# A change to a kernel

A Trainium2 kernel in Tile. Each change is traced through the code before it is run; then its result is given, and at the end why.

## The inputs

From the reference program:

~~~python
D_MODEL = 1024
BATCH = 1
SEQ = 1024
DEPTH = 1
ATTN_HEADS = 8
ATTN_HEAD_DIM = 64
ATTN_WIDTH = ATTN_HEADS * ATTN_HEAD_DIM
DILATED_PATTERNS = ((128, 1), (512, 4), (2048, 16))
ATTN_BLOCK = 128
N_BUCKETS = 32
MAX_DISTANCE = 2048
NEG_INF = -1e30
HGRN_HEADS = 8
HGRN_KEY_DIM = 128
HGRN_VAL_DIM = 128
HGRN_FDIM = HGRN_HEADS * HGRN_KEY_DIM
HGRN_WIDTH = HGRN_HEADS * HGRN_VAL_DIM
HGRN_CHUNK = 64
IN_WIDTH = 4 * ATTN_WIDTH + 2 * HGRN_FDIM + 2 * HGRN_WIDTH + 2 * D_MODEL
EPS = 1e-6
kernel_name = "hybrid_dilated_attn_hgrn2_gated_merge"
_drawn_inputs = setup_inputs
def setup_inputs(seed: int = 0) -> dict:
    key = jax.random.key(seed)
    ks = jax.random.split(key, 13)
    D = D_MODEL
    nrm = lambda k, shape, fan_in: jax.random.normal(k, shape, jnp.float32) * fan_in ** -0.5
    return {
        "x": jax.random.normal(ks[0], (BATCH, SEQ, D), jnp.float32),
        "c": jax.random.normal(ks[1], (BATCH, D), jnp.float32),
        "w_ada": nrm(ks[2], (DEPTH, D, 3 * D), D),
        "b_ada": 0.02 * jax.random.normal(ks[3], (DEPTH, 3 * D), jnp.float32),
        "norm_g": 1.0 + 0.05 * jax.random.normal(ks[4], (DEPTH, D), jnp.float32),
        "w_in": nrm(ks[5], (DEPTH, D, IN_WIDTH), D),
        "hgrn_onorm_g": 1.0 + 0.05 * jax.random.normal(ks[6], (DEPTH, HGRN_VAL_DIM), jnp.float32),
        "w_branch_a": nrm(ks[7], (DEPTH, ATTN_WIDTH, D), ATTN_WIDTH),
        "w_branch_b": nrm(ks[8], (DEPTH, HGRN_WIDTH, D), HGRN_WIDTH),
        "w_out": nrm(ks[9], (DEPTH, D, D), D),
        "rel_bias": 0.5 * jax.random.normal(ks[10], (N_BUCKETS, ATTN_HEADS), jnp.float32),
        "hgrn_lb": 0.5 * jax.random.normal(ks[11], (DEPTH + 1, HGRN_FDIM), jnp.float32),
        "final_g": 1.0 + 0.05 * jax.random.normal(ks[12], (D,), jnp.float32),
    }
def setup_inputs(seed=0):
    import zlib
    import numpy as np
    out = dict(_drawn_inputs(seed))
    spreads = {}
    factors = {'b_ada': 3.341, 'norm_g': 2.793, 'hgrn_onorm_g': 3.719, 'hgrn_lb': 5.468}
    for name, (base, spread) in spreads.items():
        noise = np.random.default_rng([zlib.crc32(name.encode()), seed]).standard_normal(out[name].shape)
        drawn = base * np.exp(spread * noise) if base else spread * noise
        out[name] = __import__('jax').numpy.asarray(drawn.astype(out[name].dtype))
    for name, factor in factors.items():
        out[name] = (out[name] * factor).astype(out[name].dtype)
    return out
~~~

## The kernel

This version passes the check below. Parts that the changes do not touch are left out, as marked.

~~~python
import math
from contextlib import ExitStack
import numpy as np
import concourse.bass as bass
import concourse.tile as tile
from concourse import mybir
from concourse._compat import with_exitstack
F32 = mybir.dt.float32
F32R = mybir.dt.float32r
BF16 = mybir.dt.bfloat16
I32 = mybir.dt.int32
AF = mybir.ActivationFunctionType
ALU = mybir.AluOpType
PSUM = bass.MemoryType.PSUM
DRAM = bass.MemoryType.DRAM
P = 128
S = 1024
D = 1024
KT = D // P
NH = 8
E = 64
AW = NH * E
NHB = 8
N_BUCKETS = 32
MAX_DISTANCE = 2048
PATTERNS = ((128, 1), (512, 4), (2048, 16))
NEG = -1e30
EPS = 1e-6
TOEP = 1152
LEVELS = (1, 2, 4, 8, 16)
C_C, C_G, C_B, C_LB, C_ON, C_W = 0, 8, 16, 40, 56, 64
K_ID, K_M, K_W = 0, 128, 128 + 32 * 6
def _consts():
# ... lines 34 to 36 left out
    half = N_BUCKETS // 2
# ... lines 38 to 42 left out
    for window, dilation in PATTERNS:
        count += (delta >= 0) & (delta <= window) & (delta % dilation == 0)
    logc = np.where(count > 0, np.log(np.maximum(count, 1)), NEG).astype(np.float32)[None]
    p = np.arange(P)[:, None] % 32
    t = np.arange(32)[None]
    masks = [p == t]
    for h in LEVELS:
        masks.append(((p // h) % 2 == 0) & (t // h == p // h + 1))
    k = np.zeros((P, K_W), np.float32)
    k[:, K_ID:K_ID + P] = np.eye(P)
    k[:, K_M:] = np.concatenate(masks, axis=1)
    return k, onehot, logc
STEP = 0.66
ATT_W = 13.0
N_GB = 3
N_GA0 = 1
class Stream:
    def __init__(self, kit):
        self.kit, self.specs, self.keys = kit, [], {}
        self.loaded = self.split = self.at = 0
        self.cur = None
        self.raws, self.parts = {}, {}
    def add(self, spec, key=None):
        self.specs.append(spec)
        if key is not None:
            self.keys[key] = len(self.specs)
    def ahead(self, at):
        while self.loaded < min(len(self.specs), at + 3):
            self.raws[self.loaded] = self.kit.load(self.specs[self.loaded])
            self.loaded += 1
        while self.split < min(len(self.specs), at + 2):
            self.parts[self.split] = self.kit.split(self.specs[self.split], self.raws.pop(self.split))
            self.split += 1
    def step(self):
# ... lines 77 to 89 left out
        return True
    def need(self, key):
        while self.at < self.keys[key]:
            self.step()
    def drain(self):
        while self.step():
            pass
class Filler:
    def __init__(self, stream):
        self.stream, self.owed, self.scale, self.limit = stream, 0.0, 1.0, 0
    def __call__(self, us):
        self.owed += us * self.scale
        while self.owed >= STEP and self.stream.at < self.limit:
            self.owed -= STEP
            self.stream.step()
class Spec:
    def __init__(self, src, a, b, run, mul=None, dst=None, keep=False):
        self.src, self.a, self.b, self.run, self.mul, self.dst, self.keep = src, a, b, run, mul, dst, keep
@with_exitstack
def hybrid_layer(ctx: ExitStack, tc: tile.TileContext, x, w_ada, b_ada, w_in, w_branch_a, w_branch_b, w_out,
                 rel_bias, final_g, smalls, consts, onehot, logc, out, tap=None):
    nc = tc.nc
    ctx.enter_context(tc.manual_schedule(engines={mybir.EngineType.PE}))
    cpool = ctx.enter_context(tc.tile_pool(name="cpool", bufs=1))
    wpool = ctx.enter_context(tc.tile_pool(name="wpool", bufs=3))
    dram = ctx.enter_context(tc.tile_pool(name="dram", bufs=1, space=DRAM))
    hctx = ctx.enter_context(ExitStack())
    hpool = hctx.enter_context(tc.tile_pool(name="hpool", bufs=1))
    sm = cpool.tile([P, C_W], F32, name="sm")
    kc = cpool.tile([P, K_W], F32, name="kc")
    ones = cpool.tile([P, P], F32, name="ones")
    nc.sync.dma_start(sm, smalls)
    nc.scalar.dma_start(kc, consts)
    nc.gpsimd.memset(ones, 1.0)
    ident = kc[:, K_ID:K_ID + P]
    hTh = hpool.tile([P, KT, S], F32R, name="hTh")
    hTl = hpool.tile([P, KT, S], F32R, name="hTl")
    toep_d = dram.tile([NH, TOEP], F32, name="toep_d")
    oa_d = dram.tile([4, P, S], F32, name="oa_d")
    ga_d = dram.tile([KT, P, S], F32, name="ga_d")
    gb_d = dram.tile([KT, P, S], F32, name="gb_d")
    ya_d = dram.tile([KT, P, S], F32, name="ya_d")
    kp = lambda w: w.rearrange("(k p) n -> p k n", p=P)
    w_in_k, wba_k, wbb_k = kp(w_in), kp(w_branch_a), kp(w_branch_b)
    def sub(out_, a, hi):
        nc.vector.tensor_tensor(out_, a, hi.bitcast(F32), ALU.subtract)
    class Kit:
        @staticmethod
        def load(spec):
            raw = wpool.tile([P, spec.a, spec.b], F32, name="w_raw")
            nc.sync.dma_start(raw, spec.src)
            return raw
        @staticmethod
        def split(spec, raw):
            if spec.mul is not None:
                nc.vector.tensor_tensor(raw[:, 0], raw[:, 0], spec.mul(), ALU.mult)
            if spec.dst is None:
                hi = wpool.tile([P, spec.a, spec.b], F32R, name="w_hi")
                lo = wpool.tile([P, spec.a, spec.b], F32R, name="w_lo")
            else:
                hi, lo = spec.dst()
            nc.scalar.copy(hi, raw)
            sub(lo, raw, hi)
            return hi, lo
    stream = Stream(Kit)
    fill = Filler(stream)
    def mm3(ps, ah, al, bh, bl, start, stop):
        nc.tensor.matmul(ps, ah, bh, start=start, stop=False)
        nc.tensor.matmul(ps, ah, bl, start=False, stop=False)
        nc.tensor.matmul(ps, al, bh, start=False, stop=stop)
    def add_T(pool, src, col, evac, key=None, a=KT, rhs=None, tag="pp"):
        idx = len(stream.specs)
        def run(parts):
            hi, lo = parts[idx]
            bh, bl = (hTh, hTl) if rhs is None else rhs
            ev = evac()
            for th in range(2):
                ps = pool().tile([P, 512], F32, name=tag)
                sl = slice(512 * th, 512 * th + 512)
                for k in range(a):
                    mm3(ps, hi[:, k], lo[:, k], bh[:, k, sl], bl[:, k, sl], k == 0, k == a - 1)
                    if k == a - 1:
                        ev(ps, th)
                    yield
        stream.add(Spec(src[:, :, col:col + P], a, P, run), key)
    def add_N(pool, src, col, evac, key=None, tag="pp"):
        idx = len(stream.specs)
        def run0(parts):
            return iter(())
        def run(parts):
            ev = evac()
            for tt in range(0, 8, 2):
                ps = pool().tile([P, 2, 256], F32, name=tag)
                for t in range(2):
                    ts = slice(P * (tt + t), P * (tt + t) + P)
                    for k in range(KT):
                        hi, lo = parts[idx + k // 4]
                        mm3(ps[:, t], hTh[:, k, ts], hTl[:, k, ts], hi[:, k % 4], lo[:, k % 4], k == 0, k == KT - 1)
                        if k == KT - 1 and t == 1:
                            ev(ps, tt)
                        if k % 2 == 1:
                            yield
            parts.pop(idx)
        stream.add(Spec(src[:, 0:4, col:col + 256], 4, 256, run0, keep=True))
        stream.add(Spec(src[:, 4:8, col:col + 256], 4, 256, run), key)
    QA, KA, VA, ZA = 0, AW, 2 * AW, 3 * AW
    QB, FB, IB, ZB = 4 * AW, 4 * AW + D, 4 * AW + 2 * D, 4 * AW + 3 * D
    GA, GB = 4 * AW + 4 * D, 4 * AW + 5 * D
    pkx = ExitStack()
    packs, pools = {}, {}
    def evac_q(pair):
        qs = [pools["pk"].tile([P, S], F32R, name="qp") for _ in range(2)]
        for hh in range(2):
            packs[2 * pair + hh] = [qs[hh], None, None]
        def evac(ps, th):
            sl = slice(512 * th, 512 * th + 512)
            for hh in range(2):
                src = ps[E * hh:E * hh + E]
                nc.scalar.mul(qs[hh][0:E, sl], src, E ** -0.5)
                nc.vector.scalar_tensor_tensor(qs[hh][E:P, sl], src, E ** -0.5, qs[hh][0:E, sl].bitcast(F32),
                                               ALU.mult, ALU.subtract)
        return evac
    def evac_k(pair):
        k1 = [pools["pk"].tile([P, S], F32R, name="k1") for _ in range(2)]
        k2 = [pools["pk"].tile([P, S], F32R, name="k2") for _ in range(2)]
        for hh in range(2):
            packs[2 * pair + hh][1:] = [k1[hh], k2[hh]]
        def evac(ps, th):
            sl = slice(512 * th, 512 * th + 512)
            for hh in range(2):
                src = ps[E * hh:E * hh + E]
                for o in (0, E):
                    nc.scalar.copy(k1[hh][o:o + E, sl], src)
                for o in (0, E):
                    sub(k2[hh][o:o + E, sl], src, k1[hh][0:E, sl])
        return evac
    def evac_raw(dst):
        def evac(ps, th):
            g = pools["pk"].tile([P, 512], F32, name="gst", bufs=2)
            nc.scalar.copy(g, ps)
            nc.sync.dma_start(dst[:, 512 * th:512 * th + 512], g)
        return evac
    def evac_v(quad):
        vq = vqs[quad] = pools["ap1"].tile([P, 8, 4, P], F32R, name="vq")
        def evac(ps, tt):
            src = ps.rearrange("p t (h e) -> p t h e", h=4)
            for t in range(2):
                nc.scalar.copy(vq[:, tt + t, :, 0:E], src[:, t])
                sub(vq[:, tt + t, :, E:2 * E], src[:, t], vq[:, tt + t, :, 0:E])
        return evac
# ... lines 240 to 262 left out
    with ExitStack() as st:
        px = st.enter_context(tc.tile_pool(name="ps_x", bufs=1, space=PSUM))
        pm = st.enter_context(tc.tile_pool(name="ps_main", bufs=1, space=PSUM))
        with ExitStack() as sb:
            sp = sb.enter_context(tc.tile_pool(name="start", bufs=1, side="right"))
            sp2 = sb.enter_context(tc.tile_pool(name="start2", bufs=2, side="right"))
            sc = sp.tile([P, KT], F32, name="sc")
            nc.scalar.activation(sc, sm[:, C_C:C_C + KT], AF.Sigmoid)
            nc.vector.tensor_tensor(sc, sc, sm[:, C_C:C_C + KT], ALU.mult)
            b1 = sp.tile([P, KT], F32, name="b1")
            nc.vector.tensor_scalar(b1, sm[:, C_B + KT:C_B + 2 * KT], 1.0, None, ALU.add)
            half = sp.tile([P, 1], F32, name="half")
            nc.gpsimd.memset(half, -0.5)
            w_ada_k = kp(w_ada)
            def load_wa(j):
                wa = sp2.tile([P, KT, 2, P], F32, name="wa", bufs=4)
                nc.sync.dma_start(wa[:, :, 0, :], w_ada_k[:, :, D + j * P:D + (j + 1) * P])
                nc.sync.dma_start(wa[:, :, 1, :], w_ada_k[:, :, j * P:(j + 1) * P])
                return wa
            def accumulate(wa):
                accs = [sp2.tile([P, 2 * P], F32, name=f"acc{n}") for n in range(2)]
                for k in range(KT):
                    wk, acc = wa[:, k].rearrange("p a b -> p (a b)"), accs[k % 2]
                    if k < 2:
                        nc.scalar.mul(acc, wk, sc[:, k:k + 1])
                    else:
                        nc.vector.scalar_tensor_tensor(acc, wk, sc[:, k:k + 1], acc, ALU.mult, ALU.add)
                nc.vector.tensor_tensor(accs[0], accs[0], accs[1], ALU.add)
                return accs[0]
            def modulation(j, acc):
                pmod = px.tile([P, 2], F32, name="pmod")
                for a in range(2):
                    nc.tensor.matmul(pmod[:, a:a + 1], acc[:, a * P:(a + 1) * P], ones[:, 0:1], start=True, stop=True)
                mod = sp2.tile([P, 2], F32, name="mod")
                nc.vector.scalar_tensor_tensor(mod[:, 0:1], pmod[:, 0:1], b1[:, j:j + 1], sm[:, C_G + j:C_G + j + 1],
                                               ALU.add, ALU.mult)
                nc.vector.tensor_tensor(mod[:, 1:2], pmod[:, 1:2], sm[:, C_B + j:C_B + j + 1], ALU.add)
                return mod
            xs = []
            ss = sp.tile([P, 8], F32, name="ss")
            rs = sp.tile([P, 8], F32, name="rs")
            xt0 = sp.tile([P, KT, 512], F32, name="xt0")
            first = [Spec(w_in_k[:, :, c:c + P], KT, P, None) for c in (GA, QA, KA)]
            raws, units, was = [], [], {}
            def load_x(t):
                xt = sp.tile([P, D], F32, name=f"x{t}")
                nc.sync.dma_start(xt, x[t * P:(t + 1) * P, :])
                xs.append(xt)
            def norm_x(t):
                junk = sp2.tile([P, D], BF16, name="junk")
                nc.scalar.activation(junk, xs[t], AF.Square, accum_out=ss[:, t:t + 1])
                nc.vector.tensor_scalar(rs[:, t:t + 1], ss[:, t:t + 1], 1.0 / D, EPS, ALU.mult, ALU.add)
                nc.gpsimd.tensor_tensor(rs[:, t:t + 1], rs[:, t:t + 1], half, ALU.pow)
                nc.vector.tensor_scalar(xs[t], xs[t], rs[:, t:t + 1], None, ALU.mult)
            def split_first(u):
                hi = wpool.tile([P, KT, P], F32R, name="w_hi")
                lo = wpool.tile([P, KT, P], F32R, name="w_lo")
                nc.scalar.copy(hi, raws[u])
                nc.gpsimd.tensor_tensor(lo, raws[u], hi.bitcast(F32), ALU.subtract)
                units.append((hi, lo))
# ... lines 323 to 333 left out
            def turn_x(j, th, name):
                pt = (px if name == "pxt" else pm).tile([P, 512], F32, name=name)
                for t in range(4):
                    nc.tensor.transpose(pt[:, t * P:(t + 1) * P], xs[4 * th + t][:, j * P:(j + 1) * P], ident)
                return pt
            def make_h(j, th, src, mod):
                sl = slice(512 * th, 512 * th + 512)
                hj = sp2.tile([P, 512], F32, name="hj", bufs=3)
                nc.scalar.activation(hj, src, AF.Identity, bias=mod[:, 1:2], scale=mod[:, 0:1])
                nc.scalar.copy(hTh[:, j, sl], hj)
                sub(hTl[:, j, sl], hj, hTh[:, j, sl])
            def first_products(j, ths, us=(0, 1, 2)):
                for u, th in ((u, th) for th in ths for u in us):
                    hi, lo = units[u]
                    sl = slice(512 * th, 512 * th + 512)
                    mm3(main[u, th], hi[:, j], lo[:, j], hTh[:, j, sl], hTl[:, j, sl], j == 0, j == KT - 1)
# ... lines 350 to 352 left out
            def turn_first(j):
                pt = turn_x(j, 0, spare_banks[j % 4])
                if j % 2:
                    nc.vector.tensor_copy(xt0[:, j], pt)
                else:
                    nc.scalar.copy(xt0[:, j], pt)
# ... lines 359 to 369 left out
            main = {(u, th): pm.tile([P, 512], F32, name=f"pm{u}_{th}") for u in range(3) for th in range(2)}
# ... lines 371 to 381 left out
            rb = sp.tile([N_BUCKETS, NH], F32, name="rb")
            nc.scalar.dma_start(rb, rel_bias)
            def bias_row(b):
                sl = slice(384 * b, 384 * b + 384)
                oh = sp2.tile([N_BUCKETS, 384], F32, name="oh", bufs=1)
                lc = sp2.tile([NH, 384], F32, name="lc", bufs=1)
                nc.scalar.dma_start(oh, onehot[:, sl])
                nc.scalar.dma_start(lc, logc[:, sl].to_broadcast([NH, 384]))
                pb = px.tile([NH, 384], F32, name="pmod")
                nc.tensor.matmul(pb, rb, oh, start=True, stop=True)
                nc.vector.tensor_tensor(lc, pb, lc, ALU.add)
                nc.scalar.dma_start(toep_d[:, sl], lc)
# ... lines 394 to 407 left out
        pools["pk"] = pkx.enter_context(tc.tile_pool(name="packs", bufs=3, side="right"))
        evs = (evac_raw(ga_d[0]), evac_q(0), evac_k(0))
# ... lines 410 to 412 left out
    with ExitStack() as at:
        ap1 = at.enter_context(tc.tile_pool(name="att1", bufs=1, side="right"))
        ap2 = at.enter_context(tc.tile_pool(name="att2", bufs=2, side="right"))
        pp = at.enter_context(tc.tile_pool(name="ps_p", bufs=2, space=PSUM))
        psS = at.enter_context(tc.tile_pool(name="ps_s", bufs=2, space=PSUM))
        psT = at.enter_context(tc.tile_pool(name="ps_t", bufs=2, space=PSUM))
        psO = at.enter_context(tc.tile_pool(name="ps_o", bufs=2, space=PSUM))
        oas, toeps = {}, {}
        pools["ap1"], pools["pp"] = ap1, pp
        def load_toep(h):
            toeps[h] = ap2.tile([P, S], F32, name="toep")
            nc.sync.dma_start(toeps[h], bass.AP(tensor=toep_d.tensor, offset=toep_d.offset + h * TOEP,
                                                ap=[[1, P], [1, S]]))
        def score(h, i):
            qp, k1, k2 = packs[h]
            kw = P * (i + 1)
            s = ap2.tile([P, 256 * (i // 2 + 1)], F32, name=f"s{i // 2}")
            st2 = ap2.tile([P, 4], F32, name="st2", bufs=8)
            prev = 3.0e38
            for ks in range(0, kw, 512):
                w = min(512, kw - ks)
                ps = psS.tile([P, 512], F32, name="pss")
# ... lines 435 to 444 left out
        def turn(h, j, m, pn):
            pt = psT.tile([P, 512], F32, name="pt")
# ... lines 447 to 453 left out
            pth = ap2.tile([P, 512], F32R, name="pth", bufs=3)
            ptl = ap2.tile([P, 512], F32R, name="ptl", bufs=3)
# ... lines 456 to 458 left out
        def value(h, j, m, parts):
            vq, hh, hq, oa = vqs[h // 4], h % 2, h % 4, oas[h // 2]
            if m == 0:
                pos[h, j] = psO.tile([P, 256], F32, name="po")
# ... lines 463 to 469 left out
            if m == j:
                t1 = ap2.tile([E, 256], F32, name="t1")
# ... lines 472 to 481 left out
        def begin(n):
            h, j = items[n]
            if j == 0:
# ... lines 485 to 490 left out
                if h % 2 == 0:
                    oas[h // 2] = ap1.tile([P, S], F32, name="oa")
# ... lines 493 to 498 left out
        late = []
        def run_late(keep):
            while len(late) > keep:
                if late[0][:3] == (4, 0, 0):
                    stream.need("v1")
                    fill.limit = limits[4]
                value(*late.pop(0))
# ... lines 506 to 508 left out
        for n, (h, j) in enumerate(items):
            nxt = begin(n + 2) if n + 2 < len(items) else iter(())
            for m in range(j + 1):
                late.append((h, j, m, turn(h, j, m, rows[n])))
                next(nxt, None)
                fill(0.8)
                if m == j:
# ... lines 516 to 518 left out
                fill(0.8)
            rows[n] = None
        run_late(0)
        stream.drain()
    pkx.close()
    obx = ExitStack()
    obp = obx.enter_context(tc.tile_pool(name="obp", bufs=1, side="right"))
    ob = [obp.tile([P, S], F32, name=f"ob{h}") for h in range(NHB)]
    with ExitStack() as ba:
        b1p = ba.enter_context(tc.tile_pool(name="ba1", bufs=1, side="right"))
        b2p = ba.enter_context(tc.tile_pool(name="ba2", bufs=2, side="right"))
        pp2 = ba.enter_context(tc.tile_pool(name="ps_pa", bufs=4, space=PSUM))
        oah = b1p.tile([P, 4, S], F32R, name="oah")
        oal = b1p.tile([P, 4, S], F32R, name="oal")
        P2 = lambda: pp2
        def evac_z(m):
            oa = b2p.tile([P, S], F32, name="oar")
            nc.sync.dma_start(oa, oa_d[m])
            def evac(ps, th):
                sl = slice(512 * th, 512 * th + 512)
                sg = b2p.tile([P, 512], F32, name="sg")
                nc.scalar.activation(sg, ps, AF.Sigmoid)
                nc.vector.tensor_tensor(sg, ps, sg, ALU.mult)
                nc.vector.tensor_tensor(oa[:, sl], oa[:, sl], sg, ALU.mult)
                nc.scalar.copy(oah[:, m, sl], oa[:, sl])
                sub(oal[:, m, sl], oa[:, sl], oah[:, m, sl])
            return evac
        sgs = {}
        def evac_a(m):
            for th in range(2):
                sgs[m, th] = b2p.tile([P, 512], F32, name="sga", bufs=4)
                nc.sync.dma_start(sgs[m, th], ga_d[m][:, 512 * th:512 * th + 512])
                nc.scalar.activation(sgs[m, th], sgs[m, th], AF.Sigmoid)
            def evac(ps, th):
                y = b2p.tile([P, 512], F32, name="ya")
                nc.vector.tensor_tensor(y, ps, sgs[m, th], ALU.mult)
                nc.sync.dma_start(ya_d[m][:, 512 * th:512 * th + 512], y)
            return evac
        for m in range(4):
            add_T(P2, w_in_k, ZA + m * P, lambda m=m: evac_z(m))
        for m in range(KT):
            add_T(P2, wba_k, m * P, lambda m=m: evac_a(m), a=4, rhs=(oah, oal))
        stream.drain()
    with ExitStack() as hg:
        g1 = hg.enter_context(tc.tile_pool(name="hg1", bufs=1, side="right"))
        g2 = hg.enter_context(tc.tile_pool(name="hg2", bufs=2, side="right"))
        pph = hg.enter_context(tc.tile_pool(name="ps_ph", bufs=3, space=PSUM))
        plv = hg.enter_context(tc.tile_pool(name="ps_lv", bufs=2, space=PSUM))
        ptr = hg.enter_context(tc.tile_pool(name="ps_tr", bufs=1, space=PSUM))
        pou = hg.enter_context(tc.tile_pool(name="ps_ou", bufs=2, space=PSUM))
        P3 = lambda: pph
        half = g1.tile([P, 8], F32, name="halfh")
        nc.gpsimd.memset(half, -0.5)
        lbt = g1.tile([P, 6, 8], F32, name="lbt")
        l0, l1 = sm[:, C_LB:C_LB + 8], sm[:, C_LB + 8:C_LB + 16]
# ... lines 574 to 578 left out
        nc.scalar.activation(e1, e1, AF.Exp)
        nc.vector.tensor_tensor(tm, e0, e1, ALU.add)
        nc.vector.reciprocal(tm, tm)
        nc.vector.tensor_tensor(lb, e0, tm, ALU.mult)
        nc.vector.tensor_scalar(oml, lb, -1.0, 1.0, ALU.mult, ALU.add)
        am = g1.tile([P, 8, P], F32, name="amat")
        nc.gpsimd.memset(am, 0.0)
        its, fqs, kks, zss = {}, {}, {}, {}
        qb = g1.tile([P, 2, S], F32, name="qb")
        qq = qb[:, 1]
        def evac_i(pairh):
            it = its[pairh] = g2.tile([P, 8, 256], F32, name="it")
            def evac(ps, tt):
                nc.scalar.copy(it[:, tt:tt + 2, :], ps)
            return evac
        def evac_f(h):
            fq = fqs[h] = g2.tile([P, S], F32, name="tot")
            kk = kks[h] = g2.tile([P, S], F32, name="kk")
            def evac(ps, th):
                sl = slice(512 * th, 512 * th + 512)
                nc.scalar.activation(fq[:, sl], ps, AF.Sigmoid)
                nc.vector.tensor_scalar(fq[:, sl], fq[:, sl], oml[:, h:h + 1], lb[:, h:h + 1], ALU.mult, ALU.add)
                nc.vector.tensor_scalar(kk[:, sl], fq[:, sl], -1.0, 1.0, ALU.mult, ALU.add)
            return evac
        def zs_tile(h):
            zss[h] = g1.tile([P, S], F32, name="zs")
            return zss[h]
        def evac_silu(dst):
            def evac(ps, th):
                sl = slice(512 * th, 512 * th + 512)
                nc.scalar.activation(dst[:, sl], ps, AF.Sigmoid)
                nc.vector.tensor_tensor(dst[:, sl], ps, dst[:, sl], ALU.mult)
            return evac
        def evac_gb(m):
            def evac(ps, th):
                g = g2.tile([P, 512], F32, name="gst")
                nc.scalar.copy(g, ps)
                nc.sync.dma_start(gb_d[m][:, 512 * th:512 * th + 512], g)
            return evac
        def mask(n):
            return kc[:, K_M + 32 * n:K_M + 32 * n + 32].unsqueeze(1).to_broadcast([P, 8, 32])
        def c3(t):
            return t.rearrange("p (c t) -> p c t", c=8)
        def recurrence(h):
            fq, kk = fqs[h], kks[h]
            iv = its[h // 2][:, :, P * (h % 2):P * (h % 2) + P]
            yield 2.6
            nc.vector.tensor_tensor(qq, qb[:, 0], fq, ALU.mult)
            dg = g2.tile([P, 256], F32, name="dg", bufs=1)
            d3 = c3(dg)
            def small(n):
                pl = plv.tile([P, 8, n, 32], F32, name="plv")
                for c in range(8):
                    for b in range(4):
                        o = c * P + b * 32
                        nc.tensor.matmul(pl[32 * b:32 * b + 32, c], kk[:, o:o + 32], qb[:, 2 - n:2, o:o + 32],
                                         start=True, stop=True)
                return pl
            n, hl = S // 2, 1
            while hl < P:
# ... lines 639 to 646 left out
                elif hl == 32:
                    pl = plv.tile([P, 256], F32, name="plv")
# ... lines 649 to 656 left out
                else:
                    pl = plv.tile([P, 512], F32, name="plv")
# ... lines 659 to 667 left out
                tn = g2.tile([P, S // 2], F32, name="totn")
# ... lines 669 to 675 left out
            kt = g1.tile([P, 8, P], F32, name="kt")
            for g in range(2):
                pt = ptr.tile([P, 4, P], F32, name="ptr")
# ... lines 679 to 682 left out
            st = g1.tile([P, 8, P], F32, name="st")
            for g in range(2):
                pu = pou.tile([P, 4, P], F32, name="pou")
# ... lines 686 to 696 left out
            ss = g2.tile([P, 8], F32, name="ssh")
            on = g1.tile([P, 8, P], F32, name="on")
            pos = []
            for g in range(2):
                yield 1.9
                po = pou.tile([P, 4, P], F32, name="pou")
                pos.append(po)
                for cc in range(4):
                    c = 4 * g + cc
                    nc.tensor.matmul(po[:, cc], am[:, c], iv[:, c], start=True, stop=c == 0)
                    if c > 0:
                        nc.tensor.matmul(po[:, cc], qq[:, c * P:(c + 1) * P], st[:, c], start=False, stop=True)
                jk = g2.tile([P, P], F32, name="jk")
                for cc in range(4):
                    nc.scalar.activation(jk, po[:, cc], AF.Square, accum_out=ss[:, 4 * g + cc:4 * g + cc + 1])
                sg = ss[:, 4 * g:4 * g + 4]
                nc.vector.tensor_scalar(sg, sg, 1.0 / P, EPS, ALU.mult, ALU.add)
                nc.gpsimd.tensor_tensor(sg, sg, half[:, 0:4], ALU.pow)
                nc.vector.tensor_tensor(on[:, 4 * g:4 * g + 4], po, sg.unsqueeze(2).to_broadcast([P, 4, P]), ALU.mult)
            yield 3.3
            for g in range(2):
                pt = ptr.tile([P, 4, P], F32, name="ptr")
                for cc in range(4):
                    nc.tensor.transpose(pt[:, cc], on[:, 4 * g + cc], ident)
                sl = slice(512 * g, 512 * g + 512)
                nc.vector.scalar_tensor_tensor(ob[h][:, sl], pt.rearrange("p c t -> p (c t)"), sm[:, C_ON:C_ON + 1],
                                               zss[h][:, sl], ALU.mult, ALU.mult)
                yield 1.3
            if tap:
                tap("ob", ob[h], lambda o: o[h])
        add_N(P3, w_in_k, IB, lambda: evac_i(0), "i0")
        for h in range(NHB):
            if h == 0:
                add_T(P3, w_in_k, FB, lambda: evac_f(0), "f0")
                add_T(P3, w_in_k, QB, lambda: evac_silu(qb[:, 0]), "q0")
            add_T(P3, w_in_k, ZB + h * P, lambda h=h: evac_silu(zs_tile(h)), f"z{h}")
            if h < NHB - 1:
                if h % 2 == 0 and h + 2 < NHB:
                    add_N(P3, w_in_k, IB + 256 * (h // 2 + 1), lambda h=h: evac_i(h // 2 + 1), f"i{h // 2 + 1}")
                add_T(P3, w_in_k, FB + (h + 1) * P, lambda h=h: evac_f(h + 1), f"f{h + 1}")
                add_T(P3, w_in_k, QB + (h + 1) * P, lambda: evac_silu(qb[:, 0]), f"q{h + 1}")
        for m in range(N_GB, KT):
            add_T(P3, w_in_k, GB + m * P, lambda m=m: evac_gb(m), f"gb{m}")
        fill.scale, fill.owed, fill.limit = 1.3, 0.0, len(stream.specs)
        stream.need("q0")
        for h in range(NHB):
            stream.need(f"q{h}")
            for us in recurrence(h):
                fill(us)
        stream.drain()
    hctx.close()
    obhx = ExitStack()
    mo = obhx.enter_context(tc.tile_pool(name="mgo", bufs=1))
    obh = mo.tile([P, KT, S], F32R, name="obh")
    obl = mo.tile([P, KT, S], F32R, name="obl")
    for h in range(NHB):
        nc.scalar.copy(obh[:, h], ob[h])
        sub(obl[:, h], ob[h], obh[:, h])
    obx.close()
    with ExitStack() as mg:
        m1 = mg.enter_context(tc.tile_pool(name="mg1", bufs=1, side="right"))
        yh = m1.tile([P, KT, S], F32R, name="yh")
        yl = m1.tile([P, KT, S], F32R, name="yl")
        gate = m1.tile([P, D], F32, name="gate")
        fop = []
        with ExitStack() as mb:
            m2 = mb.enter_context(tc.tile_pool(name="mg2", bufs=2, side="right"))
            ppm = mb.enter_context(tc.tile_pool(name="ps_pm", bufs=4, space=PSUM))
            P4 = lambda: ppm
            def evac_m(m):
                ya = m2.tile([P, S], F32, name="yar")
                nc.sync.dma_start(ya, ya_d[m])
                gb = m2.tile([P, S], F32, name="gbr")
                nc.sync.dma_start(gb, gb_d[m])
                nc.scalar.activation(gb, gb, AF.Sigmoid)
                def evac(ps, th):
                    sl = slice(512 * th, 512 * th + 512)
                    nc.vector.tensor_tensor(gb[:, sl], ps, gb[:, sl], ALU.mult)
                    nc.vector.tensor_tensor(ya[:, sl], ya[:, sl], gb[:, sl], ALU.add)
                    nc.scalar.copy(yh[:, m, sl], ya[:, sl])
                    sub(yl[:, m, sl], ya[:, sl], yh[:, m, sl])
                return evac
            base = len(stream.specs)
            def run0(parts):
                return iter(())
            def run_two(parts):
                evs = [evac_m(0), evac_m(1)]
                ps = [[ppm.tile([P, 512], F32, name="pp") for th in range(2)] for u in range(2)]
                for k in range(KT):
                    for u in range(2):
                        hi, lo = parts[base + u]
                        for th in range(2):
                            sl = slice(512 * th, 512 * th + 512)
                            mm3(ps[u][th], hi[:, k], lo[:, k], obh[:, k, sl], obl[:, k, sl], k == 0, k == KT - 1)
                for u in range(2):
                    for th in range(2):
                        evs[u](ps[u][th], th)
                parts.pop(base)
                return iter(())
            stream.add(Spec(wbb_k[:, :, 0:P], KT, P, run0, keep=True))
            stream.add(Spec(wbb_k[:, :, P:2 * P], KT, P, run_two), "m1")
            for m in range(2, KT):
                add_T(P4, wbb_k, m * P, lambda m=m: evac_m(m), f"m{m}", rhs=(obh, obl))
            stream.need("m1")
            scg = m2.tile([P, KT], F32, name="scg", bufs=1)
            nc.scalar.activation(scg, sm[:, C_C:C_C + KT], AF.Sigmoid)
            nc.vector.tensor_tensor(scg, scg, sm[:, C_C:C_C + KT], ALU.mult)
            acc = m2.tile([P, D], F32, name="accg", bufs=1)
            for k in range(KT):
                wg = m2.tile([P, D], F32, name="ld")
                nc.sync.dma_start(wg, w_ada[k * P:(k + 1) * P, 2 * D:3 * D])
                if k == 0:
                    nc.vector.tensor_scalar(acc, wg, scg[:, 0:1], None, ALU.mult)
                else:
                    nc.vector.scalar_tensor_tensor(acc, wg, scg[:, k:k + 1], acc, ALU.mult, ALU.add)
            bg = m2.tile([P, D], F32, name="ld")
            nc.sync.dma_start(bg, b_ada[:, 2 * D:3 * D].to_broadcast([P, D]))
            stream.need("m4")
            for th in range(2):
                sl = slice(512 * th, 512 * th + 512)
                pg = ppm.tile([P, 512], F32, name="pp")
# ... lines 818 to 820 left out
            def wo_dst(k):
                if k < 2:
                    return None
                def dst():
                    return (fop[0].tile([P, 1, D], F32R, name=f"woh{k}"), fop[0].tile([P, 1, D], F32R, name=f"wol{k}"))
                return dst
            obase = len(stream.specs)
            def run_wo(k):
                def run(parts):
                    wo[k] = parts[obase + k]
                    return iter(())
                return run
            for k in range(KT):
                sp_ = Spec(w_out[k * P:(k + 1) * P, :].unsqueeze(1), 1, D, run_wo(k), mul=lambda: gate, dst=wo_dst(k))
                stream.add(sp_, f"wo{k}")
            stream.need("m7")
        obhx.close()
        with ExitStack() as fo:
            f1 = fo.enter_context(tc.tile_pool(name="fo1", bufs=1))
            fop.append(f1)
            f2 = fo.enter_context(tc.tile_pool(name="fo2", bufs=2))
            f4 = fo.enter_context(tc.tile_pool(name="fo4", bufs=4))
            pfo = fo.enter_context(tc.tile_pool(name="ps_fo", bufs=8, space=PSUM))
            half = f1.tile([P, 1], F32, name="halff")
            nc.gpsimd.memset(half, -0.5)
            fg = f1.tile([P, D], F32, name="fg")
            nc.sync.dma_start(fg, final_g.to_broadcast([P, D]))
            def finish(t, pst):
                ts = slice(P * t, P * t + P)
                xr = f2.tile([P, D], F32, name="xr")
                nc.sync.dma_start(xr, x[ts, :])
                s4 = f2.tile([P, 4], F32, name="s4")
                def end(th):
                    sl = slice(512 * th, 512 * th + 512)
                    nc.vector.tensor_tensor(xr[:, sl], pst[th], xr[:, sl], ALU.add)
                    jk = f2.tile([P, 512], F32, name="jko")
                    nc.scalar.activation(jk, xr[:, sl], AF.Square, accum_out=s4[:, th:th + 1])
                    if th == 1:
                        nc.vector.tensor_tensor(s4[:, 2:3], s4[:, 0:1], s4[:, 1:2], ALU.add)
                        nc.vector.tensor_scalar(s4[:, 2:3], s4[:, 2:3], 1.0 / D, EPS, ALU.mult, ALU.add)
                        nc.gpsimd.tensor_tensor(s4[:, 3:4], s4[:, 2:3], half, ALU.pow)
                        xo = f2.tile([P, D], F32, name="xo")
                        nc.vector.scalar_tensor_tensor(xo, xr, s4[:, 3:4], fg, ALU.mult, ALU.mult)
                        nc.sync.dma_start(out[ts, :], xo)
                return end
            def mm_out(ps, t, th, k):
                ts, sl = slice(P * t, P * t + P), slice(512 * th, 512 * th + 512)
                wh, wl = wo[k]
                mm3(ps, yh[:, k, ts], yl[:, k, ts], wh[:, 0, sl], wl[:, 0, sl], k == 0, k == KT - 1)
            psf = {(t, th): pfo.tile([P, 512], F32, name="pfo") for t in range(4) for th in range(2)}
            ends = [finish(t, [psf[t, 0], psf[t, 1]]) for t in range(4)]
            for k in range(KT):
                stream.need(f"wo{k}")
                for t in range(4):
                    for th in range(2):
                        mm_out(psf[t, th], t, th, k)
                        if k == KT - 1:
                            ends[t](th)
            for t in range(4, 8):
                pst = [pfo.tile([P, 512], F32, name="pfo") for th in range(2)]
                end = finish(t, pst)
                for th in range(2):
                    for k in range(KT):
                        mm_out(pst[th], t, th, k)
                    end(th)
_OUTS = [((1024, 1024), "float32")]
def _arrays(inputs):
    f = {k: np.ascontiguousarray(v) for k, v in inputs.items()}
    cols = lambda a: a.reshape(-1, P).T
    smalls = np.concatenate([
        cols(f["c"]), cols(f["norm_g"]), cols(f["b_ada"]), cols(f["hgrn_lb"]), cols(f["hgrn_onorm_g"]),
        np.zeros((P, C_W - C_ON - 1), np.float32)], axis=1)
    k, onehot, logc = _consts()
    return {
        "x": f["x"].reshape(S, D), "w_ada": f["w_ada"].reshape(D, 3 * D), "b_ada": f["b_ada"].reshape(1, 3 * D),
        "w_in": f["w_in"].reshape(D, -1), "w_branch_a": f["w_branch_a"].reshape(AW, D),
        "w_branch_b": f["w_branch_b"].reshape(D, D), "w_out": f["w_out"].reshape(D, D),
        "rel_bias": f["rel_bias"], "final_g": f["final_g"].reshape(1, D),
        "smalls": smalls, "consts": k, "onehot": onehot, "logc": logc,
    }
def kernel(**inputs):
# ... lines 902 to 905 left out
    for name, a in _arrays(inputs).items():
        a = np.ascontiguousarray(a)
        arrays[f"in_{name}_dram"] = a
        args.append(nc.dram_tensor(f"in_{name}_dram", a.shape, mybir.dt.from_np(a.dtype), kind="ExternalInput").ap())
    for i, (shape, dtype) in enumerate(_OUTS):
        dt = mybir.dt.from_np(np.dtype(dtype))
        args.append(nc.dram_tensor(f"out_{i}_dram", shape, dt, kind="ExternalOutput").ap())
# ... lines 913 to 917 left out
~~~

## The check

Each version is built for the chip and then run in the instruction-level simulator with its race detector on. The run must end, and the outputs must be finite and agree with the reference within bounds. A version can fail by a data race, a semaphore race, a deadlock, NaN or inf, wrong values, a read of memory that it has not written, or a refusal by the build. The simulator fills memory that was never written with NaN and refuses most reads of bytes that still belong to an earlier tile. Tile gives a tile its slot at its first write; tiles of one tag take their slots in the order in which the code first writes them, while other ready work may be reordered; a deadlock over slots is found when the kernel is built.

## Change 1, to the kernel above

~~~diff
--- before.py
+++ after.py
@@ -53,7 +53,7 @@
     k[:, K_M:] = np.concatenate(masks, axis=1)
     return k, onehot, logc
 STEP = 0.66
-ATT_W = 13.0
+ATT_W = 15.0
 N_GB = 3
 N_GA0 = 1
 class Stream:
@@ -155,8 +155,8 @@
     fill = Filler(stream)
     def mm3(ps, ah, al, bh, bl, start, stop):
         nc.tensor.matmul(ps, ah, bh, start=start, stop=False)
-        nc.tensor.matmul(ps, ah, bl, start=False, stop=False)
-        nc.tensor.matmul(ps, al, bh, start=False, stop=stop)
+        nc.tensor.matmul(ps, al, bh, start=False, stop=False)
+        nc.tensor.matmul(ps, ah, bl, start=False, stop=stop)
     def add_T(pool, src, col, evac, key=None, a=KT, rhs=None, tag="pp"):
         idx = len(stream.specs)
         def run(parts):
@@ -524,6 +524,8 @@
     obx = ExitStack()
     obp = obx.enter_context(tc.tile_pool(name="obp", bufs=1, side="right"))
     ob = [obp.tile([P, S], F32, name=f"ob{h}") for h in range(NHB)]
+    phx = ExitStack()
+    pools["ph"] = phx.enter_context(tc.tile_pool(name="ps_ph", bufs=3, space=PSUM))
     with ExitStack() as ba:
         b1p = ba.enter_context(tc.tile_pool(name="ba1", bufs=1, side="right"))
         b2p = ba.enter_context(tc.tile_pool(name="ba2", bufs=2, side="right"))
@@ -558,15 +560,17 @@
             add_T(P2, w_in_k, ZA + m * P, lambda m=m: evac_z(m))
         for m in range(KT):
             add_T(P2, wba_k, m * P, lambda m=m: evac_a(m), a=4, rhs=(oah, oal))
-        stream.drain()
+        stream.keys["ya"] = len(stream.specs)
+        add_N(lambda: pools["ph"], w_in_k, IB, lambda: pools["evac_i"](0), "i0")
+        stream.need("ya")
     with ExitStack() as hg:
         g1 = hg.enter_context(tc.tile_pool(name="hg1", bufs=1, side="right"))
         g2 = hg.enter_context(tc.tile_pool(name="hg2", bufs=2, side="right"))
-        pph = hg.enter_context(tc.tile_pool(name="ps_ph", bufs=3, space=PSUM))
+        hg.enter_context(phx)
         plv = hg.enter_context(tc.tile_pool(name="ps_lv", bufs=2, space=PSUM))
         ptr = hg.enter_context(tc.tile_pool(name="ps_tr", bufs=1, space=PSUM))
         pou = hg.enter_context(tc.tile_pool(name="ps_ou", bufs=2, space=PSUM))
-        P3 = lambda: pph
+        P3 = lambda: pools["ph"]
         half = g1.tile([P, 8], F32, name="halfh")
         nc.gpsimd.memset(half, -0.5)
         lbt = g1.tile([P, 6, 8], F32, name="lbt")
@@ -591,6 +595,7 @@
             def evac(ps, tt):
                 nc.scalar.copy(it[:, tt:tt + 2, :], ps)
             return evac
+        pools["evac_i"] = evac_i
         def evac_f(h):
             fq = fqs[h] = g2.tile([P, S], F32, name="tot")
             kk = kks[h] = g2.tile([P, S], F32, name="kk")
@@ -612,7 +617,10 @@
         def evac_gb(m):
             def evac(ps, th):
                 g = g2.tile([P, 512], F32, name="gst")
-                nc.scalar.copy(g, ps)
+                if m == KT - 1 and th == 1:
+                    nc.vector.tensor_copy(g, ps)
+                else:
+                    nc.scalar.copy(g, ps)
                 nc.sync.dma_start(gb_d[m][:, 512 * th:512 * th + 512], g)
             return evac
         def mask(n):
@@ -622,8 +630,8 @@
         def recurrence(h):
             fq, kk = fqs[h], kks[h]
             iv = its[h // 2][:, :, P * (h % 2):P * (h % 2) + P]
-            yield 2.6
             nc.vector.tensor_tensor(qq, qb[:, 0], fq, ALU.mult)
+            yield 4.0
             dg = g2.tile([P, 256], F32, name="dg", bufs=1)
             d3 = c3(dg)
             def small(n):
@@ -714,6 +722,7 @@
                 nc.gpsimd.tensor_tensor(sg, sg, half[:, 0:4], ALU.pow)
                 nc.vector.tensor_tensor(on[:, 4 * g:4 * g + 4], po, sg.unsqueeze(2).to_broadcast([P, 4, P]), ALU.mult)
             yield 3.3
+            stream.need(f"z{h}")
             for g in range(2):
                 pt = ptr.tile([P, 4, P], F32, name="ptr")
                 for cc in range(4):
@@ -724,34 +733,59 @@
                 yield 1.3
             if tap:
                 tap("ob", ob[h], lambda o: o[h])
-        add_N(P3, w_in_k, IB, lambda: evac_i(0), "i0")
+        def add_gb(m):
+            add_T(P3, w_in_k, GB + m * P, lambda: evac_gb(m))
         for h in range(NHB):
             if h == 0:
                 add_T(P3, w_in_k, FB, lambda: evac_f(0), "f0")
                 add_T(P3, w_in_k, QB, lambda: evac_silu(qb[:, 0]), "q0")
+            if h == NHB - 1:
+                add_gb(N_GB)
             add_T(P3, w_in_k, ZB + h * P, lambda h=h: evac_silu(zs_tile(h)), f"z{h}")
             if h < NHB - 1:
                 if h % 2 == 0 and h + 2 < NHB:
                     add_N(P3, w_in_k, IB + 256 * (h // 2 + 1), lambda h=h: evac_i(h // 2 + 1), f"i{h // 2 + 1}")
                 add_T(P3, w_in_k, FB + (h + 1) * P, lambda h=h: evac_f(h + 1), f"f{h + 1}")
                 add_T(P3, w_in_k, QB + (h + 1) * P, lambda: evac_silu(qb[:, 0]), f"q{h + 1}")
-        for m in range(N_GB, KT):
-            add_T(P3, w_in_k, GB + m * P, lambda m=m: evac_gb(m), f"gb{m}")
+        for m in range(N_GB + 1, KT):
+            add_gb(m)
         fill.scale, fill.owed, fill.limit = 1.3, 0.0, len(stream.specs)
+        stream.keys["gb"] = base = len(stream.specs)
+        def run_two(parts):
+            evs = [pools["evac_m"](u) for u in range(2)]
+            ps = [[pools["pm"].tile([P, 512], F32, name="pp") for th in range(2)] for u in range(2)]
+            for k in range(KT):
+                for th in range(2):
+                    sl = slice(512 * th, 512 * th + 512)
+                    for u in range(2):
+                        hi, lo = parts[base + u]
+                        mm3(ps[u][th], hi[:, k], lo[:, k], obh[:, k, sl], obl[:, k, sl], k == 0, k == KT - 1)
+            for u in range(2):
+                for th in range(2):
+                    evs[u](ps[u][th], th)
+            parts.pop(base)
+            return iter(())
+        stream.add(Spec(wbb_k[:, :, 0:P], KT, P, lambda parts: iter(()), keep=True))
+        stream.add(Spec(wbb_k[:, :, P:2 * P], KT, P, run_two), "m1")
         stream.need("q0")
         for h in range(NHB):
             stream.need(f"q{h}")
             for us in recurrence(h):
                 fill(us)
-        stream.drain()
+        stream.need("gb")
+        stream.ahead(base)
     hctx.close()
     obhx = ExitStack()
     mo = obhx.enter_context(tc.tile_pool(name="mgo", bufs=1))
     obh = mo.tile([P, KT, S], F32R, name="obh")
     obl = mo.tile([P, KT, S], F32R, name="obl")
+    region = ExitStack()
+    region.enter_context(tc.manual_schedule(engines={mybir.EngineType.Activation, mybir.EngineType.DVE}))
     for h in range(NHB):
-        nc.scalar.copy(obh[:, h], ob[h])
-        sub(obl[:, h], ob[h], obh[:, h])
+        for th in range(2):
+            sl = slice(512 * th, 512 * th + 512)
+            nc.scalar.copy(obh[:, h, sl], ob[h][:, sl])
+            sub(obl[:, h, sl], ob[h][:, sl], obh[:, h, sl])
     obx.close()
     with ExitStack() as mg:
         m1 = mg.enter_context(tc.tile_pool(name="mg1", bufs=1, side="right"))
@@ -759,6 +793,7 @@
         yl = m1.tile([P, KT, S], F32R, name="yl")
         gate = m1.tile([P, D], F32, name="gate")
         fop = []
+        pfo = mg.enter_context(tc.tile_pool(name="ps_fo", bufs=4, space=PSUM))
         with ExitStack() as mb:
             m2 = mb.enter_context(tc.tile_pool(name="mg2", bufs=2, side="right"))
             ppm = mb.enter_context(tc.tile_pool(name="ps_pm", bufs=4, space=PSUM))
@@ -776,28 +811,11 @@
                     nc.scalar.copy(yh[:, m, sl], ya[:, sl])
                     sub(yl[:, m, sl], ya[:, sl], yh[:, m, sl])
                 return evac
-            base = len(stream.specs)
-            def run0(parts):
-                return iter(())
-            def run_two(parts):
-                evs = [evac_m(0), evac_m(1)]
-                ps = [[ppm.tile([P, 512], F32, name="pp") for th in range(2)] for u in range(2)]
-                for k in range(KT):
-                    for u in range(2):
-                        hi, lo = parts[base + u]
-                        for th in range(2):
-                            sl = slice(512 * th, 512 * th + 512)
-                            mm3(ps[u][th], hi[:, k], lo[:, k], obh[:, k, sl], obl[:, k, sl], k == 0, k == KT - 1)
-                for u in range(2):
-                    for th in range(2):
-                        evs[u](ps[u][th], th)
-                parts.pop(base)
-                return iter(())
-            stream.add(Spec(wbb_k[:, :, 0:P], KT, P, run0, keep=True))
-            stream.add(Spec(wbb_k[:, :, P:2 * P], KT, P, run_two), "m1")
             for m in range(2, KT):
                 add_T(P4, wbb_k, m * P, lambda m=m: evac_m(m), f"m{m}", rhs=(obh, obl))
+            pools["pm"], pools["evac_m"] = ppm, evac_m
             stream.need("m1")
+            region.close()
             scg = m2.tile([P, KT], F32, name="scg", bufs=1)
             nc.scalar.activation(scg, sm[:, C_C:C_C + KT], AF.Sigmoid)
             nc.vector.tensor_tensor(scg, scg, sm[:, C_C:C_C + KT], ALU.mult)
@@ -840,7 +858,7 @@
             fop.append(f1)
             f2 = fo.enter_context(tc.tile_pool(name="fo2", bufs=2))
             f4 = fo.enter_context(tc.tile_pool(name="fo4", bufs=4))
-            pfo = fo.enter_context(tc.tile_pool(name="ps_fo", bufs=8, space=PSUM))
+            pf2 = fo.enter_context(tc.tile_pool(name="ps_f2", bufs=4, space=PSUM))
             half = f1.tile([P, 1], F32, name="halff")
             nc.gpsimd.memset(half, -0.5)
             fg = f1.tile([P, D], F32, name="fg")
@@ -850,24 +868,40 @@
                 xr = f2.tile([P, D], F32, name="xr")
                 nc.sync.dma_start(xr, x[ts, :])
                 s4 = f2.tile([P, 4], F32, name="s4")
+                def total(sl, ps, a):
+                    nc.vector.tensor_tensor(xr[:, sl], ps, xr[:, sl], ALU.add)
+                    jk = f2.tile([P, 512], F32, name="jko")
+                    nc.scalar.activation(jk[:, :sl.stop - sl.start], xr[:, sl], AF.Square, accum_out=s4[:, a:a + 1])
+                xo = f2.tile([P, D], F32, name="xo")
                 def end(th):
-                    sl = slice(512 * th, 512 * th + 512)
-                    nc.vector.tensor_tensor(xr[:, sl], pst[th], xr[:, sl], ALU.add)
-                    jk = f2.tile([P, 512], F32, name="jko")
-                    nc.scalar.activation(jk, xr[:, sl], AF.Square, accum_out=s4[:, th:th + 1])
+                    total(slice(512 * th, 512 * th + 512), pst[th], th)
                     if th == 1:
                         nc.vector.tensor_tensor(s4[:, 2:3], s4[:, 0:1], s4[:, 1:2], ALU.add)
                         nc.vector.tensor_scalar(s4[:, 2:3], s4[:, 2:3], 1.0 / D, EPS, ALU.mult, ALU.add)
                         nc.gpsimd.tensor_tensor(s4[:, 3:4], s4[:, 2:3], half, ALU.pow)
-                        xo = f2.tile([P, D], F32, name="xo")
                         nc.vector.scalar_tensor_tensor(xo, xr, s4[:, 3:4], fg, ALU.mult, ALU.mult)
                         nc.sync.dma_start(out[ts, :], xo)
-                return end
-            def mm_out(ps, t, th, k):
-                ts, sl = slice(P * t, P * t + P), slice(512 * th, 512 * th + 512)
+                def last(sl, ps, a):
+                    total(sl, ps, a)
+                    nc.vector.tensor_tensor(xo[:, sl], xr[:, sl], fg[:, sl], ALU.mult)
+                    if a == 1:
+                        nc.vector.tensor_tensor(s4[:, 0:1], s4[:, 0:1], s4[:, 1:2], ALU.add)
+                        nc.vector.tensor_scalar(s4[:, 0:1], s4[:, 0:1], 1.0 / D, EPS, ALU.mult, ALU.add)
+                    if a == 2:
+                        nc.vector.scalar_tensor_tensor(s4[:, 2:3], s4[:, 2:3], 1.0 / D, s4[:, 0:1], ALU.mult, ALU.add)
+                        nc.gpsimd.tensor_tensor(s4[:, 3:4], s4[:, 2:3], half, ALU.pow)
+                        nc.scalar.mul(xo[:, :512], xo[:, :512], s4[:, 3:4])
+                        nc.scalar.dma_start(out[ts, :512], xo[:, :512])
+                        nc.vector.tensor_scalar(xo[:, 512:], xo[:, 512:], s4[:, 3:4], None, ALU.mult)
+                        nc.sync.dma_start(out[ts, 512:], xo[:, 512:])
+                return last if t == 7 else end
+            def mm_out(ps, t, sl, k):
+                ts = slice(P * t, P * t + P)
+                if isinstance(sl, int):
+                    sl = slice(512 * sl, 512 * sl + 512)
                 wh, wl = wo[k]
                 mm3(ps, yh[:, k, ts], yl[:, k, ts], wh[:, 0, sl], wl[:, 0, sl], k == 0, k == KT - 1)
-            psf = {(t, th): pfo.tile([P, 512], F32, name="pfo") for t in range(4) for th in range(2)}
+            psf = {(t, th): (pfo if t < 2 else pf2).tile([P, 512], F32, name="pfo") for t in range(4) for th in range(2)}
             ends = [finish(t, [psf[t, 0], psf[t, 1]]) for t in range(4)]
             for k in range(KT):
                 stream.need(f"wo{k}")
@@ -877,12 +911,19 @@
                         if k == KT - 1:
                             ends[t](th)
             for t in range(4, 8):
-                pst = [pfo.tile([P, 512], F32, name="pfo") for th in range(2)]
+                pst = [(pfo if t < 6 else pf2).tile([P, 512], F32, name="pfo") for th in range(2)]
                 end = finish(t, pst)
-                for th in range(2):
-                    for k in range(KT):
-                        mm_out(pst[th], t, th, k)
-                    end(th)
+                if t < 7:
+                    for th in range(2):
+                        for k in range(KT):
+                            mm_out(pst[th], t, th, k)
+                        end(th)
+                else:
+                    pst.append(pfo.tile([P, 512], F32, name="pfo"))
+                    for a, (o, n) in enumerate(((0, 512), (512, 256), (768, 256))):
+                        for k in range(KT):
+                            mm_out(pst[a][:, :n], t, slice(o, o + n), k)
+                        end(slice(o, o + n), pst[a][:, :n], a)
 _OUTS = [((1024, 1024), "float32")]
 def _arrays(inputs):
     f = {k: np.ascontiguousarray(v) for k, v in inputs.items()}
~~~

### Trace

1. The hunks, in order.
   - `ATT_W` becomes 15.0, a pacing constant whose use is in left-out lines.
   - `mm3` swaps its second and third products; the PSUM target and start/stop positions stay.
   - `phx` opens `ps_ph` (3 banks) before the `ba` block.
   - The i0 unit is queued inside `ba`, with key "ya" before it; `drain` becomes `need("ya")`.
   - `hg` adopts `phx`; `P3` reads `pools["ph"]`; `evac_i` is published in `pools`.
   - `evac_gb` copies its last half on the Vector engine.
   - `recurrence` writes `qq` before its first yield, now 4.0, and gains `need(f"z{h}")`.
   - gb3 goes before z7; the other gb units follow.
   - `run_two` and the two wbb specs are queued in `hg`, with key "gb"; `need("gb")` and `ahead(base)` replace `drain`.
   - `region` schedules ACT and DVE manually; the `ob` copies go by halves; `ps_fo` (4 banks) opens before `ps_pm`, and `ps_f2` (4) opens later.
   - `finish` gains `total` and `last`; row tile 7 is done as 512+256+256 columns.

2. `mm3`: does any group lose its start? The first product `ah, bh` still carries `start=start`, and `stop` moves to the new last one. The sum has the same three terms. In `add_N`, t=0 and t=1 share one bank, and t=1 starts only after t=0's last product. The Trainium skill says `first_mm` clears bits and not data, so finished columns keep their values. Closed.

3. PSUM banks. In `ba`: `ps_ph` 3 + `ps_pa` 4 = 7. In `hg`: 3+2+1+2 = 8. In `mb`: `ps_fo` 4 + `ps_pm` 4 = 8. In `fo`: 4 + `ps_f2` 4 = 8, after `mb` has closed. `ps_pa` closes before the `hg` pools open, and `hg` unwinds pou, ptr, plv, then `phx`, so nesting holds.

4. Can i0 run before `evac_i` exists? `add_N` calls `ev = evac()` inside the generator `run`, so at its first `next`. `need("ya")` stops when `at` reaches the spec count taken before i0's two specs. `step` is left out; could it chain into a following spec once one ends? Unchanged code bears on this. After `need("m7")` come the `wo` specs, whose `run` returns an empty iterator. A chaining `step` would run through wo0 to wo1, and `ahead` would split wo2, calling `fop[0]` while `fop` is still empty. The starting version passes, so a step ends at most one spec. i0 therefore runs in `need("q0")`, after `pools["evac_i"] = evac_i`.

5. The same point protects `run_two`, a plain function that executes when called. `fill.limit` is set before the two wbb specs are added, so it equals `base`; `need("gb")` stops at `at == base`; `ahead(base)` only loads and splits specs base and base+1. `run_two` then runs under `need("m1")`, after `pools["pm"], pools["evac_m"] = ppm, evac_m` and after `obh`/`obl` are bound. The name `base` is not rebound later (`obase` differs). `run_two` reads `parts[base]`, held by `keep=True`, and pops it.

6. Weight slots, 3 per tag. In `need("m1")`, the step at base+1 splits m2 while base and base+1 are live: three `w_hi`, three `w_lo`. m2 takes the slot of gb7, whose matmuls come earlier in PE order. For i0: i0a held, i0b, f0 make three as well. A [P,4,256] unit and a [P,8,128] unit are both 4096 bytes per partition.

7. `qq` before the yield: are its sources ready? `need(f"q{h}")` has run f{h} and then q{h}, so `fqs[h]` and `qb[:, 0]` are written. Could fill overwrite `qb[:, 0]` before `small` reads it through `qb[:, 2 - n:2]`? The first yield grants 4.0·1.3/0.66, about 7 or 8 steps. Before q{h+1}'s first evacuation come z{h} (17 steps), f{h+1} (17) and 8 of q: 42 steps, and 76 on heads with an i unit. The intervening yields in `recurrence` are partly left out, but the growth is about 3 steps. Earlier readers of `qq` are ordered by Tile.

8. `zs` has one slot. If fill runs past q{h+1} into z{h+1} while head h still has to read `zss[h]`, the new tile's first write waits for that read. Transposes needed by that read come later on PE, so a cycle would need three more `ps_ph` tiles queued ahead, some 24 steps. The change adds about 2.8 steps per head; the total of hidden yields cannot be formed. For h = 7, gb3 (17) and z7 (17) follow q7, and `need("z7")` guarantees that `zss[7]` exists before it is read. gb3 itself uses only `gst`. No printed line shows a cycle.

9. The gb change: a VectorE copy from PSUM fp32 to SBUF fp32 is legal. gb_d[0..2] lie outside this loop, as before; gb3 and `range(N_GB + 1, KT)` cover 3..7 once each.

10. Manual ACT and DVE order in `region`: is any instruction placed before something it needs? Code order is the 16 copy/sub pairs over `ob`; the m2 split; sigmoids of `gbr` for m=0,1; 64 `mm3` calls on PE; then evacuations u=0,1, th=0,1. Each waits only on earlier work or on DMAs. `yar` and `gbr` have 2 slots and 2 tiles each, and four `pp` tiles fill the four banks. SBUF that once held `ob` is released by the copies, which come first. The halves 0..511 and 512..1023 for 8 heads cover `obh`/`obl` fully. `region.close()` comes after `need("m1")`. How nested `manual_schedule` combines with the PE one is not shown; either way Tile supplies the dependencies.

11. Output slots. `psf` puts t=0,1 in `pfo` and t=2,3 in `pf2`; t=4,5 reuse `pfo`, t=6,7 reuse `pf2`, and the extra tile of t=7 is the ninth in `pfo`, taking t=4's first slot after `end(0)` of t=4 has read it. First writes occur in creation order. `xo`, created earlier, gets its slot only at its first write, in order t=0..7, with 2 slots.

12. `last` by hand. a=0: s4[0] = sum over 0..511. a=1: s4[1] over 512..767, then s4[0] = (s0+s1)/D + EPS. a=2: s4[2] over 768..1023, then s4[2]/D + s4[0], then pow -0.5 into s4[3]. By then `xo` holds xr·fg on all three ranges, and both halves are scaled and stored to `out[ts, :512]` and `out[ts, 512:]`. EPS enters once. `pst[1][:, :256]` and `pst[2][:, :256]` are written before they are read; `jk[:, :256]` lies inside its tile. `nc.scalar.mul` with a [P,1] scale already occurs in `accumulate`. `mm_out` turns an int into a slice and takes slices as they are.

13. `ATT_W`: its consumer is left out. It paces filler, while need("v1") is kept. Nothing printed turns 15.0 into a fault.

14. Weighing: no certain fault was found. The riskiest new access is `run_two` reading `obh` and `pools["pm"]` from a spec queued earlier; `fill.limit`, `need("gb")` and the assignment before `need("m1")` close it. What remains is hidden pacing (steps 7, 8, 13) and manual order. The forecast is a pass.

Verdict before the run: it passes the check (chance of passing: 82 in 100).

### Result

The version passed the check.

## Why change 1 passed

A near version deadlocked:

~~~text
DeadlockException: Deadlock detected!
Tile w_raw_6823 (needed by I-6824, InstDMACopy from kernel.py::140) is waiting for a slot of tag 'w_raw' (without tag= or offset=, a tile's tag is its name) of pool 'wpool' (bufs=3); all of that tag's slots are held by w_raw_6288, w_raw_6395, w_raw_6401.
Tile zs_6294 (needed by I-6353, InstActivation from kernel.py::613) is waiting for a slot of tag 'zs' (without tag= or offset=, a tile's tag is its name) of pool 'hg1' (bufs=1); all of that tag's slots are held by zs_5844.
[cut]
~~~

From that version to this one (the hunks that bear on the fault; 11 others are left out):

~~~diff
--- before.py
+++ after.py
@@ -110,5 +110,5 @@
                  rel_bias, final_g, smalls, consts, onehot, logc, out, tap=None):
     nc = tc.nc
-    ctx.enter_context(tc.manual_schedule(engines={mybir.EngineType.PE, mybir.EngineType.DVE, mybir.EngineType.Activation}))
+    ctx.enter_context(tc.manual_schedule(engines={mybir.EngineType.PE}))
     cpool = ctx.enter_context(tc.tile_pool(name="cpool", bufs=1))
     wpool = ctx.enter_context(tc.tile_pool(name="wpool", bufs=3))
@@ -729,8 +734,12 @@
             if tap:
                 tap("ob", ob[h], lambda o: o[h])
+        def add_gb(m):
+            add_T(P3, w_in_k, GB + m * P, lambda: evac_gb(m))
         for h in range(NHB):
             if h == 0:
                 add_T(P3, w_in_k, FB, lambda: evac_f(0), "f0")
                 add_T(P3, w_in_k, QB, lambda: evac_silu(qb[:, 0]), "q0")
+            if h == NHB - 1:
+                add_gb(N_GB)
             add_T(P3, w_in_k, ZB + h * P, lambda h=h: evac_silu(zs_tile(h)), f"z{h}")
             if h < NHB - 1:
@@ -770,4 +780,6 @@
     obh = mo.tile([P, KT, S], F32R, name="obh")
     obl = mo.tile([P, KT, S], F32R, name="obl")
+    region = ExitStack()
+    region.enter_context(tc.manual_schedule(engines={mybir.EngineType.Activation, mybir.EngineType.DVE}))
     for h in range(NHB):
         for th in range(2):
@@ -803,4 +816,5 @@
             pools["pm"], pools["evac_m"] = ppm, evac_m
             stream.need("m1")
+            region.close()
             scg = m2.tile([P, KT], F32, name="scg", bufs=1)
             nc.scalar.activation(scg, sm[:, C_C:C_C + KT], AF.Sigmoid)
~~~

The place nearest to breaking is `zs`, which has one slot (`g1` has `bufs=1`). Fill can put z{h+1}'s evacuation, `nc.scalar.activation(dst[:, sl], ps, AF.Sigmoid)`, into the code before head h's last read of `zss[h]`. That write must wait for the read, and the read, head h's `nc.vector.scalar_tensor_tensor`, stands in VectorE's code order behind z{h+1}'s `nc.vector.tensor_tensor`, which needs the write.

The near version listed `Activation` and `DVE` in the kernel-wide `manual_schedule`. Its message names this wait: `zs_6294`, needed by an `InstActivation`, against `zs_5844`. It also shows three `w_raw` tiles still held. Likely their releasing `nc.scalar.copy(hi, raw)` stands behind the blocked activation in the fixed ScalarE order; the message is cut and does not print the whole cycle.

The differing line that frees ScalarE and VectorE from that fixed order is `manual_schedule(engines={mybir.EngineType.PE})`: other ready ScalarE work may pass the waiting activation, and on VectorE head h's read may pass z{h+1}'s waiting multiply. ScalarE and VectorE are fixed only in `region`, opened after the recurrences and closed after `stream.need("m1")`, where no `zs` exists. `add_gb(N_GB)` before z7 also delays z7 by 17 steps; which of the two edits would suffice alone is not run.

That ready work may be reordered is stated under the check; that `manual_schedule` takes this freedom from an engine is read from the code, and the build message states neither.

On a chip. No chip run of this version is shown, and a pass in the simulator leaves that open.

The trace in hindsight. The forecast was right. Step 8 decided it: it named the one-slot `zs` wait and limited a cycle to PE running out of `ps_ph` tiles. It did not say that this limit depends on VectorE being left free to reorder, which it was not in the near version.

Step 10 is false in "64 `mm3` calls on PE": 8 values of k, 2 of th and 2 of u make 32 calls, or 96 matmuls.

Step 4 inferred the left-out `step`; steps 7, 8 and 13 rested on left-out yields and on the unseen use of `ATT_W`. The pass settles those doubts for the build and the simulator, and step 10's doubt about nested `manual_schedule`.

To carry over. When an engine is put under manual order while a filler interleaves another stream's evacuations, check every one-slot tile: a write placed before the old tile's last read blocks all later work on that engine, including work the read needs.
